# A change to a kernel

A Trainium2 kernel in raw Bass. Each change is traced through the code before it is run; then its result is given, and at the end why.

## The inputs

From the reference program:

~~~python
D_MODEL = 1024
BATCH = 1
SEQ = 256
DEPTH = 2
GRID_W = 64
CTX_LEN = 256
EPS = 1e-6
ROPE_THETA = 10000.0
Q_BLOCK = 128
FOURIER_WIDTH = D_MODEL // 4
FOURIER_GROUPS = 4
FOURIER_GROUP_DIM = FOURIER_WIDTH // FOURIER_GROUPS
DIFF_WIDTH = D_MODEL - FOURIER_WIDTH
DIFF_HEAD_DIM = 64
DIFF_V_DIM = 2 * DIFF_HEAD_DIM
DIFF_HEADS = DIFF_WIDTH // DIFF_V_DIM
IN_WIDTH_EVEN = 3 * DIFF_WIDTH + FOURIER_WIDTH
ATTN_SCALE = DIFF_HEAD_DIM ** -0.5
LAMBDA_STD = 0.1
CONV_WIDTH = 31
D_FF = -(-8 * D_MODEL // (3 * 256)) * 256
HEAD_DIM = 64
CONV_CH = 256
CONV_WIDTH_2 = 3
HGRN_HEADS = 4
HGRN_DK = 64
HGRN_DV = 64
HGRN_QK = HGRN_HEADS * HGRN_DK
HGRN_WIDTH = HGRN_HEADS * HGRN_DV
CHUNK = 64
FOX_HEADS = 8
FOX_WIDTH = FOX_HEADS * HEAD_DIM
MIX_WIDTH = CONV_CH + HGRN_WIDTH + FOX_WIDTH
MIX_IN_SIZES = (CONV_CH, CONV_CH, CONV_CH,
                HGRN_QK, HGRN_QK, HGRN_WIDTH, HGRN_WIDTH,
                FOX_WIDTH, FOX_WIDTH, FOX_WIDTH, FOX_HEADS)
D_FF_2 = 2816
def setup_inputs(seed=0):
    out = dict(first_inputs(seed))
    for name, value in second_inputs(seed + 1).items():
        if name != "x":
            out[name + "_2"] = value
    return out
def setup_inputs(seed=0):
    import zlib
    import numpy as np
    out = dict(_drawn_inputs(seed))
    spreads = {}
    factors = {'ev_lambda_q2': 8.0,
     'od_pw1_b': 6.774,
     'od_dw_b': 3.988,
     'od_ln_b': 5.133,
     'od_pw2_b': 3.319,
     'ffn1_norm_2': 3.728,
     'hgrn_out_gain_2': 7.802,
     'fox_q_gain_2': 8.0,
     'fox_k_gain_2': 8.0,
     'ffn2_norm_2': 5.632}
    for name, (base, spread) in spreads.items():
        noise = np.random.default_rng([zlib.crc32(name.encode()), seed]).standard_normal(out[name].shape)
        drawn = base * np.exp(spread * noise) if base else spread * noise
        out[name] = __import__('jax').numpy.asarray(drawn.astype(out[name].dtype))
    for name, factor in factors.items():
        out[name] = (out[name] * factor).astype(out[name].dtype)
    return out
~~~

## The kernel

This version passes the check below. Parts that the changes do not touch are left out, as marked.

~~~python
from contextlib import ExitStack
import numpy as np
import concourse.bass as bass
from concourse import mybir
F32 = mybir.dt.float32
F32R = mybir.dt.float32r
U8 = mybir.dt.uint8
ALU = mybir.AluOpType
ACT = mybir.ActivationFunctionType
AX = mybir.AxisListType
P = 128
D = 1024
KD = D // P
T = 2
S = T * P
FF = 2816
KF = FF // P
NC = KF // 2
HALF = 256
CH = 2 * HALF
SLAB = 2048
RING = 4
EPS = 1e-6
GRID_W, ROPE_THETA, HD = 64, 10000.0, 64
DW, FW = 768, 256
VD = 128
HEADS1 = DW // VD
LAMBDA_INIT = 0.8 - 0.6
TAPS = 31
FOX_H, HG_H = 8, 4
MIX_IN = 3336
# ... lines 32 to 38 stand in the diff
    "ln_rows": "ln_centred ln_mean ln_normed ln_rstd ln_var",
    "hg_gates": "hg_abs hg_1e hg_lf hg_b hg_q2t hg_k2t",
    "hg_levels": "hg_dec hg_tail hg_q hg_q1 hg_q2",
# ... lines 42 to 44 left out
    "fox_statistics": "fox_s fox_max fox_inv",
    "modulations": "mods modc",
# ... lines 47 to 53 stand in the diff
    "fox_squares": "fox_sq fox_std",
    "ln_squares": "ln_silu ln_sq ln_std",
}
SEMAPHORE = {mark: sem for sem, marks in SHARED.items() for mark in marks.split()}
class Counts:
    def __init__(self, nc, ctx, known):
        self.nc, self.ctx, self.known = nc, ctx, known
        self.sems, self.n, self.table = {}, {}, {}
    def sem(self, name):
        name = SEMAPHORE.get(name, name)
        if name not in self.sems:
            self.sems[name] = self.ctx.enter_context(self.nc.semaphore(name))
        return self.sems[name]
    def up(self, name, key=0, step=1):
        assert (name, key) not in self.table, (name, key)
        shared = SEMAPHORE.get(name, name)
        self.n[shared] = self.n.get(shared, 0) + step
        self.table[name, key] = self.n[shared]
        return self.sem(name), step
    def at(self, name, key=0):
        return self.sem(name), 1 if self.known is None else self.known[name, key]
def row_tiles(w):
    return w.rearrange("(k p) n -> p k n", p=P)
def weight_slabs(A):
    slabs, first, dense = [], {}, []
    def add(parts, split=True):
        slabs.append((len(dense) if split else None, parts))
        if split:
            dense.append(len(slabs) - 1)
    def up_slab(wa, ca, wb, cb, half):
        va, vb = row_tiles(wa), row_tiles(wb)
        ks = slice(4 * half, 4 * half + 4)
        def parts(slot):
# ... lines 87 to 126 stand in the diff
    for mod in (2, 3, 4, 5):
        for s in range(4):
            ada(1, mod, s)
    down("down2", A["od_pw2_w"][0, :, :])
    chunks("up2", NC, A["ffn_w1"][1, :, :], 0, A["ffn_w3"][1, :, :], 0)
    down("down3", A["ffn_w2"][1, :, :])
    p = 3
    for l in range(2):
        for kind in ("ffn1", "mix", "ffn2"):
# ... lines 136 to 142 stand in the diff
                w = A[f"{kind}_w_in_2"][l, :, :]
                chunks(f"up{p}", NC, w, 0, w, FF)
                p += 1
                down(f"down{p}", A[f"{kind}_w_out_2"][l, :, :])
    return slabs, first, dense
COLS5 = [(0, HALF), (512, 2304), (768, 1024), (1280, 1536), (1792, 2048)]
DOWN0 = (3, 0, 1, 2)
# ... lines 150 to 152 left out
DOWNS = [(4, 0), (NC, 1), (4, 0), (NC, 1), (NC, None), (4, None), (NC, None), (NC, None), (4, None), (NC, None)]
SHIFTED = {0: (0, 2), 1: (1, 0), 2: (1, 2)}
# ... lines 155 to 166 left out
def program(nc, A, out, known):
    ctx = ExitStack()
    with ctx:
        counts = Counts(nc, ctx, known)
        up, at = counts.up, counts.at
        used_bytes = [-(-nc.sbuf_base // 32) * 32]
        def tile_at(name, shape, offset, dt=F32):
            return nc.alloc_sbuf_tensor_at(name, list(shape), dt, offset=offset)
        def place(name, shape, dt=F32, bytes_=4):
# ... lines 176 to 179 left out
        raw = [place(f"raw{r}", [P, SLAB]) for r in range(RING)]
        hi = [place(f"hi{r}", [P, SLAB], F32R) for r in range(RING)]
        lo = [place(f"lo{r}", [P, SLAB], F32R) for r in range(RING)]
        X = place("X", [P, T, D])
# ... lines 184 to 187 left out
        XN = place("XN", [P, T, D])
# ... lines 189 to 196 left out
        COLS = place("COLS", [P, A["cols"].shape[1]])
        CS = place("CS", [P, KD, 32])
        MODS = place("MODS", [P, 2, 4, KD])
        MODC = place("MODC", [P, 2, KD])
# ... lines 201 to 205 left out
        ST = place("ST", [P, 64])
        SUM = place("SUM", [P, P + 2])
        SUBG = place("SUBG", [P, 8])
        LAM = place("LAM", [P, 8])
        SS = place("SS", [P, T, 8])
        assert used_bytes[0] <= nc.sbuf_usable_end, used_bytes[0]
        bank = [ctx.enter_context(nc.psum_tensor(f"bank{b}", [P, 512], F32)) for b in range(8)]
        acc = [[bank[4 + 2 * t + n] for n in range(2)] for t in range(T)]
        tok = [slice(t * P, (t + 1) * P) for t in range(T)]
        ROW = tile_at("ROW", [P, D], gate_at + 8192)
# ... lines 216 to 227 left out
        CX = tile_at("CX", [P, T, D], ht_at + 36864)
        QT = tile_at("QT", [P, HEADS1, S], ht_at + 36864)
        ROPE = tile_at("ROPE", [P, T, 2, 32], ht_at + 43008)
        LQ = tile_at("LQ", [P, 4, HD], ht_at + 43520)
        KT = [tile_at(f"KT{i}", [P, 2, 2 * S], (gate_at + 4096, tmp_at + 12288, row_at)[i]) for i in range(3)]
# ... lines 233 to 241 left out
        DWW = tile_at("DWW", [P, KD, 32], ht_at + 37888)
# ... lines 243 to 246 left out
        UM = tile_at("UM", [P, T, MIX_IN - FOX_H], ht_at)
# ... lines 248 to 261 left out
        CU = tile_at("CU", [P, T, HALF], gate_at + 4096)
        CUT = tile_at("CUT", [P, 2, S + 4], gate_at + 6144)
        CBT = tile_at("CBT", [P, 2, S], gate_at + 8256)
# ... lines 265 to 278 left out
        vec = A["vec"]
        def col(name, n=KD):
            return COLS[:, vec[name]:vec[name] + n]
        slabs, first, dense = weight_slabs(A)
        quarter_at = {g: key[1:] for key, g in first.items() if key[0] == "ada"}
        o_cx, o_cb, o_cc, o_hq, o_hf, o_hv, o_hg, o_fq, o_fk, o_fv = 0, 256, 512, 768, 1024, 1280, 1536, 1792, 2304, 2816
        def tensor_engine(pe):
# ... lines 286 to 293 left out
            def half_chunk(d, half, groups, signal=True):
                r = ready(d)
                for k in range(4):
                    kk = 4 * half + k
                    wh, wl = hi[r][:, k * CH:(k + 1) * CH], lo[r][:, k * CH:(k + 1) * CH]
# ... lines 299 to 302 left out
                return last
            def ada_slab(l, mod, s, b):
# ... lines 305 to 323 stand in the diff
                pe.matmul(b[:, :], SUM[0:99, 0:P], ROW[0:99, h * 512:(h + 1) * 512], start=True,
                          stop=True).then_inc(*up("gate_sum", (l, mod, h)))
# ... lines 326 to 334 left out
            for s in range(4):
                ada_slab(0, 0, s, bank[s // 2])
            pe.wait_ge(*at("small_in", 1))
            pe.wait_ge(*at("xn_in", (0, 1)))
            columns_of("x_turned", XN, (4, 5, 6, 7), KD)
# ... lines 340 to 348 stand in the diff
                for h in range(2):
                    for t in range(T):
                        last = pe.transpose(b[:, h * S + t * P:h * S + (t + 1) * P], src[:, t, o + h * P:o + (h + 1) * P],
# ... lines 352 to 354 left out
            N = len(units)
            scored = ((4, 5), (0, 1))
            def diff_scores(u):
                h, t = units[u]
                if u >= 2:
                    pe.wait_ge(*at("diff_exp", (u - 2, 1)))
                for c in range(2):
                    cs = slice(c * HD, (c + 1) * HD)
                    last = pe.matmul(bank[scored[u % 2][c]][:, :], QT[cs, h, tok[t]], KT[h // 2][cs, h % 2, :], start=True,
                                     stop=True)
                last.then_inc(*up("diff_scored", u))
# ... lines 366 to 397 left out
            for c in (2, 3, 4):
# ... lines 399 to 404 left out
                else:
                    pe.wait_ge(*at("row", (0, c - 1, 1)))
# ... lines 407 to 430 left out
                pe.wait_ge(*at("row", (0, c, 0)))
# ... lines 432 to 482 left out
            def turn_pair(i, b):
                pe.wait_ge(*at("diff_normed", i))
# ... lines 485 to 488 left out
                last.then_inc(*up("o_turned", i))
            for u in range(N):
# ... lines 491 to 503 stand in the diff
                    pe.wait_ge(*at("o_full", 3))
                    turn_pair(0, bank[7])
# ... lines 506 to 508 left out
            diff_values(N - 1)
            def turn(p, t):
                rows = XN if p in SHIFTED else X
                if p in SHIFTED:
                    pe.wait_ge(*at("normed", (p, t)))
# ... lines 514 to 523 left out
            def down(p, xh, xl, late, order=None, before=None):
                nslab, d = DOWNS[p][0], first[f"down{p}"]
                order = order or range(nslab)
# ... lines 527 to 837 left out
            def conv3(l):
                yield
                for n in range(2):
# ... lines 841 to 845 left out
                    for k in range(2):
                        for t in range(T):
                            src = CU[:, t, k * P:(k + 1) * P] if n == 0 else UM[:, t, o_cb + k * P:o_cb + (k + 1) * P]
# ... lines 849 to 901 left out
        def scalar_engine(act):
            def split(d):
                if d >= len(dense):
                    return
                g, r = dense[d], d % RING
                act.wait_ge(*at(f"landed{g % RING}", (g, 1)))
                if d >= RING:
                    act.wait_ge(*at("used", d - RING))
                act.activation(hi[r][:, :], raw[g % RING][:, :], ACT.Copy).then_inc(*up("hi", d))
            def ada_row(l, mod, h, b):
                if h == 0 and (l, mod) != (0, 0):
# ... lines 913 to 915 left out
                    else:
                        act.wait_ge(*at("ada_turned", before))
                act.wait_ge(*at("ada_used", (l, mod, 2 * h + 1)))
                act.activation(ROW[0:98, h * CH:(h + 1) * CH], b[0:98, :], ACT.Copy).then_inc(*up("row", (l, mod, h)))
            def gate_bias(l, mod):
                act.dma_start(ROW[98:99, :], A["ada_b"][l:l + 1, mod * D:(mod + 1) * D]).then_inc(*up("bias", (l, mod), 16))
# ... lines 922 to 924 left out
            def high(name, i, dst, src, made):
                act.wait_ge(*made)
                act.activation(dst, src, ACT.Copy).then_inc(*up(name, i))
            act.dma_start(COLS[:, :], A["cols"]).then_inc(*up("cols_in", 0, 16))
# ... lines 929 to 935 stand in the diff
            junk = FULL[:, 0:4, :].rearrange("p k s -> p (k s)")
            def squares(n, src, loaded):
                act.wait_ge(*at(loaded))
# ... lines 939 to 950 stand in the diff
                if i % 2 == 0:
# ... lines 952 to 957 stand in the diff
            act.wait_ge(*at("ada_turned", (0, 1)))
            gate_bias(0, 2)
            d = first["w_in"]
            def from_x(c):
                a, b2 = COLS5[c]
                b = bank[2] if c == 1 else bank[0]
                act.wait_ge(*(at("used", d + 2 * c + 1) if c < 2 else at("x_pass", c)))
                if c == 1:
                    act.activation(UROW[:, 0, a:a + HALF], b[:, 0:HALF], ACT.Copy)
                    last = act.activation(UROW[:, 0, b2:b2 + HALF], b[:, HALF:CH], ACT.Copy)
                else:
                    last = act.activation(UROW[:, 0, a:a + CH], b[:, :], ACT.Copy)
                last.then_inc(*up("uc_act", (c, "x")))
            def from_ctx(c):
                o = COLS5[c][0] - DW
                act.wait_ge(*at("used", d + 2 * c + 1))
                act.activation(CROW[:, 0, o:o + CH], bank[2][:, :], ACT.Copy).then_inc(*up("uc_act", (c, "c")))
            def heads(n, b):
                i = (n - 3) // 2
                dst, scale = (QT[:, 2 * n:2 * n + 2, :], HD ** -0.5) if n < 3 else                     (KT[i][:, :, S:2 * S], 1.0) if n % 2 else (KT[i][:, :, 0:S], 1.0)
                act.wait_ge(*at("heads_turned", n))
                act.activation(dst, b[:, :].rearrange("p (h s) -> p h s", h=2), ACT.Copy,
                               scale=scale).then_inc(*up("heads_act", n))
            from_x(0)
# ... lines 982 to 985 left out
            act.wait_ge(*at("c_turned", 3))
            act.dma_start(ROPE[:, :, :, :], A["rope"]).then_inc(*up("rope_in", 0, 16))
# ... lines 988 to 1023 stand in the diff
            def diff_softmax(u):
                j = u % 2
                st = ST[:, 8 * j:8 * j + 8]
                act.wait_ge(*at("diff_max", (u, 1)))
                if u >= 2:
                    act.wait_ge(*at("diff_turned", u - 2))
                for c, pb in ((0, P0[j]), (1, P1[j])):
                    act.activation(pb[:, :], bank[scored[j][c]][:, :], ACT.Exp, bias=st[:, c:c + 1],
                                   accum_out=st[:, 4 + c:5 + c]).then_inc(*up("diff_exp", (u, c)))
# ... lines 1033 to 1039 left out
            def diff_values(u):
                h, t = units[u]
                act.wait_ge(*at("diff_out", u))
                if u >= 1:
                    act.wait_ge(*at("diff_sq", u - 1))
                act.activation(OSQ[:, :], OROW[:, t, h * P:(h + 1) * P], ACT.Square,
                               accum_out=SS[:, t, h:h + 1]).then_inc(*up("diff_sq", u))
# ... lines 1047 to 1055 stand in the diff
                    act.wait_ge(*at("four_t", step))
                    act.activation(U1[:, step, :], b[:, :], ACT.Copy).then_inc(*up("four_u", step))
                elif step == 2:
                    act.wait_ge(*at("four_c"))
                    act.activation(ZT[:, :, :], b[:, :].rearrange("p (m s) -> p m s", m=2), ACT.Copy).then_inc(*up("four_z"))
            def o_high(i):
# ... lines 1062 to 1067 stand in the diff
            for g in range(4):
                o = (g % 2) * HD
                act.dma_start(WB[o:o + HD, g // 2, o:o + HD], A["ev_fourier_w"][0, g, :, :]).then_inc(*up("four_w", g, 16))
            for u in range(N):
                if u + 1 < N:
                    diff_softmax(u + 1)
                diff_turn(u)
                if 1 <= u <= 3:
# ... lines 1076 to 1087 stand in the diff
            o_high(2)
            split(d + 12)
            split(d + 13)
            def rows(p, t):
                if p != 3 and p not in SHIFTED:
                    return
                st = ST[:, 2 + t:3 + t] if p == 3 else ST[:, t:t + 1]
                act.wait_ge(*at("added", (p, t)))
                act.activation(XN[:, t, :], X[:, t, :], ACT.Square, accum_out=st).then_inc(*up("sq", (p, t)))
                act.wait_ge(*at("var", (p, t)))
                act.activation(st, st, ACT.Sqrt).then_inc(*up("std", (p, t)))
# ... lines 1099 to 1102 left out
            def down(p, late):
                nslab, d = DOWNS[p][0], first[f"down{p}"]
                for s in range(nslab - 3):
                    if late is not None and s == 0:
                        late()
                    split(d + s + RING)
                rows(p, 0)
                if p < 9:
                    turn(p, 0)
                split(d + nslab - 3 + RING)
                split(d + nslab - 2 + RING)
                rows(p, 1)
            def first_chunk(p):
# ... lines 1116 to 1118 left out
                if p not in SHIFTED:
                    for t in range(T):
                        act.activation(XN[:, t, :], X[:, t, :], ACT.Square,
                                       accum_out=ST[:, t:t + 1]).then_inc(*up("sq2", (p, t)))
                    act.wait_ge(*at("var2", p))
                    act.activation(ST[:, 0:T], ST[:, 0:T], ACT.Sqrt).then_inc(*up("std2", p))
                split(d + RING)
            def ffn(p):
# ... lines 1127 to 1139 left out
                for c in range(NC):
                    if c == 0:
                        first_chunk(p)
                        if p not in SHIFTED:
                            act.wait_ge(*at("rstd2", p))
# ... lines 1145 to 1152 left out
                    for t in range(T):
                        act.activation(SG[:, t, :], bank[2 * (c % 2) + t][:, 0:HALF], ACT.Silu,
                                       scale=1.0 if p in SHIFTED else ST[:, t:t + 1]).then_inc(*up("gated_ffn", (f, c, t)))
                    split(d + 2 * c + 1 + RING)
                if p == 2:
                    act.wait_ge(*at("added", (p, 1)))
                    act.dma_start(GATE[:, 0, :], A["final_g"].partition_broadcast(P)).then_inc(*up("final_in", 0, 16))
# ... lines 1160 to 1198 left out
            def build(i):
                if i < len(TAP_GROUPS):
                    if i >= 4:
                        act.wait_ge(*at("tapped", (i - 4, len(TAP_GROUPS[i - 4]) - 1)))
                    for n, (k, j) in enumerate(TAP_GROUPS[i]):
                        act.activation(DIAG[i % 4][:, n, :], IDENT[:, :], ACT.Identity,
                                       scale=DWW[:, k, j:j + 1]).then_inc(*up("diag", (i, n)))
# ... lines 1206 to 1209 left out
            for i, taps in enumerate(TAP_GROUPS):
                jobs(2)
                for n, (k, j) in enumerate(taps):
                    if j == TAPS - 1:
                        act.wait_ge(*at("tapped", (i, n)))
                        act.activation(CV[:, k, :], bank[k % 4][:, 0:S], ACT.Identity,
                                       bias=col("od_dw_b")[:, k:k + 1]).then_inc(*up("conv_act", k))
# ... lines 1217 to 1227 left out
            for t in range(T):
                act.wait_ge(*at("ln_normed", t))
                for k in range(KD):
                    last = act.activation(FULL[:, k, tok[t]], CV[:, k, tok[t]], ACT.Silu, scale=col("od_ln_g")[:, k:k + 1],
                                          bias=col("od_ln_b")[:, k:k + 1])
# ... lines 1233 to 1297 left out
            def fox(l):
                N = FOX_H * T
# ... lines 1300 to 1336 left out
            def conv3(l):
                yield
                for n in range(2):
                    act.wait_ge(*at("c3_rows", (l, n)))
                    act.wait_ge(*at("c3_pad"))
                    dst = (CUT[:, :, 2:2 + S], CBT[:, :, :])[n]
# ... lines 1343 to 1346 left out
            def mix(p):
                l, d = MIXES[p], first[f"up{p}"]
                jobs = background([fox_decay(l), hgrn_decay(l)])
                for c in range(6):
                    if c == 0:
                        first_chunk(p)
                        act.wait_ge(*at("rstd2", p))
# ... lines 1354 to 1357 left out
                    act.activation(UM[:, 0, c * CH:(c + 1) * CH], bank[2 * (c % 2)][:, :], ACT.Identity,
                                   scale=ST[:, 0:1]).then_inc(*up("um_act", (l, c)))
# ... lines 1360 to 1366 left out
                act.activation(UM[:, 0, 6 * CH:6 * CH + HALF], bank[0][:, 0:HALF], ACT.Identity,
                               scale=ST[:, 0:1]).then_inc(*up("um_act", (l, 6)))
# ... lines 1369 to 1376 left out
            for l in range(2):
                if l == 0:
                    act.wait_ge(*at("lb_diff"))
                    act.activation(LB[:, 3:5, :], LB[:, 1:3, :], ACT.Exp).then_inc(*up("lb_exp"))
# ... lines 1381 to 1383 left out
        def vector_engine(dve):
            def split(d):
                if d >= len(dense):
                    return
                g, r = dense[d], d % RING
                dve.wait_ge(*at(f"landed{g % RING}", (g, 1)))
                if d >= RING:
                    dve.wait_ge(*at("used", d - RING))
                dve.wait_ge(*at("hi", d))
                dve.tensor_tensor(lo[r][:, :], raw[g % RING][:, :], hi[r][:, :].bitcast(F32), ALU.subtract).then_inc(*up("lo", d))
            def ada_mods(l, mod, b):
                n = (0, 1, None, 2, 3)[mod]
                sums = b[:, 0:2 * KD].rearrange("p (k c) -> p k c", c=2)
# ... lines 1397 to 1403 stand in the diff
                    gain = col(f"mix{l}" if n == 1 else f"ffn{l}")
# ... lines 1405 to 1414 stand in the diff
            def columns_of(name, banks, n, gains, shifts, h, l, k0=0, key=lambda i: i, between=None):
                for i in range(n // 2):
                    b = bank[banks[i % len(banks)]]
                    dve.wait_ge(*at(f"{name}_turned", key(i)))
                    for k in (2 * i, 2 * i + 1):
                        src = b[:, (k % 2) * S:(k % 2 + 1) * S]
                        if shifts is not None:
                            m = dve.tensor_scalar(FULL[:, k, :], src, gains[:, k:k + 1], shifts[:, k:k + 1], ALU.mult, ALU.add)
                        else:
                            m = dve.tensor_copy(FULL[:, k, :], src)
                        m.then_inc(*up(f"{name}_full", key(k)))
                    if between is not None:
# ... lines 1427 to 1449 stand in the diff
                b = bank[3] if c == 1 else bank[1]
                dve.wait_ge(*(at("used", d + 2 * c + 1) if c < 2 else at("x_pass", c)))
                if c == 1:
                    dve.tensor_copy(UROW[:, 1, a:a + HALF], b[:, 0:HALF])
                    last = dve.tensor_copy(UROW[:, 1, b2:b2 + HALF], b[:, HALF:CH])
                else:
                    last = dve.tensor_copy(UROW[:, 1, a:a + CH], b[:, :])
                last.then_inc(*up("uc_dve", (c, "x")))
            def from_ctx(c):
                o = COLS5[c][0] - DW
                dve.wait_ge(*at("used", d + 2 * c + 1))
                dve.tensor_copy(CROW[:, 1, o:o + CH], bank[3][:, :]).then_inc(*up("uc_dve", (c, "c")))
            def rotate(c, cc):
                part = UROW[:, :, cc:cc + HALF].rearrange("p t (h x d) -> p t h x d", h=4, x=2)
                x1, x2 = part[:, :, :, 0, :], part[:, :, :, 1, :]
                cos = ROPE[:, :, 0:1, :].broadcast_to([P, T, 4, 32])
                sin = ROPE[:, :, 1:2, :].broadcast_to([P, T, 4, 32])
                dve.wait_ge(*at("uc_act", (c, "x")))
                dve.wait_ge(*at("uc_dve", (c, "x")))
                if cc:
                    dve.wait_ge(*at("roped", cc - HALF))
                else:
                    dve.wait_ge(*at("rope_in"))
                for dst, u, v in ((TURNED[0], x1, cos), (TURNED[1], x2, sin), (TURNED[2], x1, sin), (TURNED[3], x2, cos)):
                    last = dve.tensor_tensor(dst[:, :, :, :], u, v, ALU.mult)
                last.then_inc(*up("rope_part", cc))
# ... lines 1476 to 1481 stand in the diff
            dve.wait_ge(*at("modc", (1, 1)))
            dve.wait_ge(*at("x_lo", 3))
            columns_of("c", (4, 5, 6, 7), KD, MODC[:, 1, :], MODC[:, 0, :], CTXh, CTXl)
# ... lines 1485 to 1518 stand in the diff
            def diff_softmax(u):
                j = u % 2
                st = ST[:, 8 * j:8 * j + 8]
                dve.wait_ge(*at("diff_scored", u))
                for c in range(2):
                    dve.tensor_reduce(st[:, c:c + 1], bank[scored[j][c]][:, :], AX.X, ALU.max,
                                      negate=True).then_inc(*up("diff_max", (u, c)))
            def diff_combine(u):
                j = u % 2
                st = ST[:, 8 * j:8 * j + 8]
# ... lines 1529 to 1531 left out
                dve.reciprocal(st[:, 6:8], st[:, 4:6]).then_inc(*up("diff_inv", u))
                dve.wait_ge(*at("diff_inv", u))
                dve.tensor_scalar(st[:, 2:3], st[:, 7:8], st[:, 4:5], LAM[:, 4:5], ALU.mult, ALU.mult).then_inc(*up("diff_rel", u))
                dve.wait_ge(*at("diff_rel", u))
                dve.scalar_tensor_tensor(out=P0[j][:, :], in0=P1[j][:, :], scalar=st[:, 2:3], in1=P0[j][:, :], op0=ALU.mult,
                                         op1=ALU.add).then_inc(*up("diff_mixed", u))
            def diff_values(u):
                h, t = units[u]
                dve.wait_ge(*at("diff_valued", u))
                dve.tensor_scalar(OROW[:, t, h * P:(h + 1) * P], bank[3][:, 0:P], ST[:, 8 * (u % 2) + 6:8 * (u % 2) + 7], None,
# ... lines 1542 to 1547 stand in the diff
            def pair_full(i, b):
                if i:
                    dve.wait_ge(*at("o_lo", i - 1))
                dve.wait_ge(*at("o_turned", i))
                dve.tensor_scalar(OT[:, 0:2, :], b[:, :].rearrange("p (k s) -> p k s", k=2), SUBG[:, 0:1], None,
                                  ALU.mult).then_inc(*up("o_full", i))
            def o_low(i):
                k = 2 if i == 3 else 0
                ks = slice(2 * i, 2 * i + 2)
# ... lines 1557 to 1569 stand in the diff
                    dve.wait_ge(*at("four_g"))
                    dve.tensor_copy(OT[:, 2:4, :], bank[7][:, :].rearrange("p (m s) -> p m s", m=2)).then_inc(*up("o_full", 3))
                    pair_norm(0)
                if u == 7:
                    o_low(3)
                    pair_full(0, bank[7])
# ... lines 1576 to 1583 stand in the diff
            o_low(2)
            split(d + 12)
            split(d + 13)
            def residual(p, t):
# ... lines 1588 to 1590 left out
                else:
                    dve.wait_ge(*at("used", first[f"down{p}"] + DOWNS[p][0] - 1))
                for n in range(2):
                    cols = slice(n * 512, n * 512 + 512)
                    src = acc[t][n][:, :]
                    if gate is None:
                        half = 0.5 if DOWNS[p][0] == NC else 1.0
                        last = dve.scalar_tensor_tensor(out=X[:, t, cols], in0=src, scalar=half, in1=X[:, t, cols],
                                                        op0=ALU.mult, op1=ALU.add)
                    else:
                        if p == 2:
                            dve.tensor_tensor(XN[:, t, cols], src, B2[:, cols], ALU.add).then_inc(*up("down_bias", (t, n)))
                            dve.wait_ge(*at("down_bias", (t, n)))
                            src = XN[:, t, cols]
# ... lines 1605 to 1610 left out
            def rows(p, t):
# ... lines 1612 to 1614 left out
                st = ST[:, 2 + t:3 + t] if p == 3 else ST[:, t:t + 1]
                dve.wait_ge(*at("sq", (p, t)))
                dve.tensor_scalar(st, st, 1.0 / D, EPS, ALU.mult, ALU.add).then_inc(*up("var", (p, t)))
                dve.wait_ge(*at("std", (p, t)))
                dve.reciprocal(st, st).then_inc(*up("rstd", (p, t)))
                dve.wait_ge(*at("rstd", (p, t)))
# ... lines 1621 to 1623 left out
                else:
                    dve.tensor_scalar(XN[:, t, :], X[:, t, :], st, None, ALU.mult).then_inc(*up("normed", (p, t)))
# ... lines 1626 to 1644 left out
            def down(p, late):
                nslab, d = DOWNS[p][0], first[f"down{p}"]
                for s in range(nslab - 3):
                    if late is not None and s == 0:
                        late()
                    split(d + s + RING)
                rows(p, 0)
                if p < 9:
                    turn(p, 0)
                split(d + nslab - 3 + RING)
                split(d + nslab - 2 + RING)
                rows(p, 1)
            def first_chunk(p):
# ... lines 1658 to 1660 left out
                if p not in SHIFTED:
                    dve.wait_ge(*at("sq2", (p, 1)))
                    dve.tensor_scalar(ST[:, 0:T], ST[:, 0:T], 1.0 / D, EPS, ALU.mult, ALU.add).then_inc(*up("var2", p))
# ... lines 1664 to 1666 left out
            def ffn(p, during=None):
                f, d = FFNS[p], first[f"up{p}"]
                def turn_chunk(c, b):
                    src = b[:, :].rearrange("p (k s) -> p k s", k=2)
# ... lines 1671 to 2120 left out
    scale = 1.0 / np.sqrt(S * HD)
# ... lines 2122 to 2132 left out
    row = np.repeat(np.arange(rows, dtype=np.float32), GRID_W)
    colm = np.tile(np.arange(GRID_W, dtype=np.float32), rows)
    half = HD // 2
# ... lines 2136 to 2147 left out
    parts, vec, n = [], {}, 0
    def add(name, a):
        nonlocal n
        a = np.asarray(a).reshape(-1, P)
        parts.append(a)
        vec[name] = n
        n += a.shape[0]
# ... lines 2155 to 2175 left out
    small, vec = columns(inputs)
# ... lines 2177 to 2188 left out
~~~

## The check

Each version is built for the chip and then run in the instruction-level simulator with its race detector on. The run must end, and the outputs must be finite and agree with the reference within bounds. A version can fail by a data race, a semaphore race, a deadlock, NaN or inf, wrong values, a read of memory that it has not written, or a refusal by the build. The simulator fills memory that was never written with NaN and refuses most reads of bytes that still belong to an earlier tile.

## Change 1, to the kernel above

~~~diff
--- before.py
+++ after.py
@@ -32,7 +32,8 @@
 LEVELS = (64, 32, 16, 8, 4, 2, 1)
 SHARED = {
     "lambdas": "lam_prod lam_sum lam_a lam subg",
-    "row_scales": "var_in rstd_in var rstd var2 rstd2",
+    "row_scales": "rstd_in var rstd var2 rstd2",
+    "diff_scales": "diff_rstd diff_normed",
     "diff_statistics": "diff_max diff_inv diff_rel diff_mixed",
     "rotated": "rope_part roped",
     "bounds": "lb lb_diff lb_max",
@@ -47,7 +48,7 @@
     "down_parts": "down_bias down_gated",
     "row_squares": "sq sq2 sq_in std std2",
     "exponents": "lam_exp lb_exp",
-    "diff_squares": "diff_sq diff_log diff_rstd",
+    "diff_squares": "diff_sq diff_std",
     "hg_logs": "hg_e hg_ln hg_sig hg_z",
     "hg_squares": "hg_rows hg_sq hg_std hg_silu",
     "fox_logs": "fox_e fox_ln",
@@ -87,40 +88,59 @@
             v = slot[:, :].rearrange("p (k n) -> p k n", k=4)
             return [(v[:, :, 0:HALF], va[:, ks, ca:ca + HALF]), (v[:, :, HALF:CH], vb[:, ks, cb:cb + HALF])]
         add(parts)
-    def down(name, w, order=None):
+    def down_slab(w, s):
+        def parts(slot):
+            d = slot[:, :].rearrange("p (k n) -> p k n", k=2)
+            return [(d[:, k, :], w[(2 * s + k) * P:(2 * s + k + 1) * P, :]) for k in range(2)]
+        add(parts)
+    def down(name, w):
         first[name] = len(dense)
-        for s in order or range(w.shape[0] // (2 * P)):
-            def parts(slot, s=s):
-                d = slot[:, :].rearrange("p (k n) -> p k n", k=2)
-                return [(d[:, k, :], w[(2 * s + k) * P:(2 * s + k + 1) * P, :]) for k in range(2)]
-            add(parts)
-    def wide_slab(w, c0, split):
+        for s in range(w.shape[0] // (2 * P)):
+            down_slab(w, s)
+    def wide_slab(w, c0):
         v = row_tiles(w)
         def parts(slot):
             d = slot[:, :].rearrange("p (k n) -> p k n", k=KD)
             return [(d[:, 4 * h:4 * h + 4, :], v[:, 4 * h:4 * h + 4, c0:c0 + HALF]) for h in range(2)]
-        add(parts, split)
+        add(parts)
     def ada(l, mod, s):
         first["ada", l, mod, s] = len(slabs)
-        wide_slab(A["ada_w"][l, :, :], mod * D + s * HALF, False)
+        v, c0, k0 = row_tiles(A["ada_w"][l, :, :]), mod * D + s // 2 * CH, 4 * (s % 2)
+        def parts(slot):
+            d = slot[:, :].rearrange("p (k n) -> p k n", k=4)
+            return [(d[:, 2 * h:2 * h + 2, :], v[:, k0 + 2 * h:k0 + 2 * h + 2, c0:c0 + CH]) for h in range(2)]
+        add(parts, False)
     def chunks(name, n, wa, ca, wb, cb, width=HALF, after=None):
         first[name] = len(dense)
         for c in range(n):
             for half in range(2):
                 up_slab(wa, ca + c * width, wb, cb + c * width, half)
-            for unit in after[c] if after else ():
-                ada(*unit)
+                if after and half == 0 and c:
+                    for unit in after[c - 1]:
+                        ada(*unit)
+    def in_slab(c, half):
+        w, (a, b) = A["ev_w_in"][0, :, :], COLS5[c]
+        up_slab(w, a, w, b, half)
     for mod in range(2):
         for s in range(4):
             ada(0, mod, s)
     first["w_in"] = len(dense)
-    for c, (a, b) in enumerate(COLS5):
+    for c in range(3):
         for half in range(2):
-            up_slab(A["ev_w_in"][0, :, :], a, A["ev_w_in"][0, :, :], b, half)
-        if c >= 2:
-            for s in range(4):
-                ada(0, c, s)
-    down("down0", A["ev_w_out"][0, :, :], DOWN0)
+            in_slab(c, half)
+    w_out = A["ev_w_out"][0, :, :]
+    first["down0"] = first["w_in"] + 10
+    for c in (2, 3, 4):
+        ada(0, c, 0)
+        for half in range(2):
+            ada(0, c, 1 + half)
+            if c < 4:
+                in_slab(c + 1, half)
+            else:
+                down_slab(w_out, DOWN0[half])
+        ada(0, c, 3)
+    for s in DOWN0[2:]:
+        down_slab(w_out, s)
     chunks("up0", NC, A["ffn_w1"][0, :, :], 0, A["ffn_w3"][0, :, :], 0, after=FFN_ADA)
     down("down1", A["ffn_w2"][0, :, :])
     chunks("up1", 4, A["od_pw1_w"][0, :, :], 0, A["od_pw1_w"][0, :, :], D)
@@ -136,7 +156,7 @@
             if kind == "mix":
                 w = A["w_mix_in_2"][l, :, :]
                 chunks(f"up{p}", 6, w, 0, w, HALF, CH)
-                wide_slab(w, 3072, True)
+                wide_slab(w, 3072)
                 p += 1
                 down(f"down{p}", A["w_mix_out_2"][l, :, :])
             else:
@@ -305,19 +325,20 @@
                 g = first["ada", l, mod, s]
                 r = g % RING
                 pe.wait_ge(*at(f"landed{r}", (g, 1)))
-                w = raw[r][:, :].rearrange("p (k n) -> p k n", k=KD)
-                half = slice((s % 2) * HALF, (s % 2 + 1) * HALF)
-                for k in range(KD):
-                    o = 32 * (k % 4)
-                    last = pe.matmul(b[o:o + 32, half], CS[:, k, :], w[:, k, :], start=(k < 4), stop=(k >= 4),
-                                     tile_position=(0, o))
+                w = raw[r][:, :].rearrange("p (k n) -> p k n", k=4)
+                for k in range(4):
+                    o = 32 * k
+                    last = pe.matmul(b[o:o + 32, :], CS[:, 4 * (s % 2) + k, :], w[:, k, :], start=(s % 2 == 0),
+                                     stop=(s % 2 == 1), tile_position=(0, o))
                 last.then_inc(*up("ada_used", (l, mod, s)))
-            def ada_turn(l, mod, b):
-                pe.wait_ge(*at("row", (l, mod, 1)))
-                for k in range(KD):
-                    last = pe.matmul(b[:, 2 * k:2 * k + 2], ROW[0:98, k * P:(k + 1) * P], SUM[0:98, P:P + 2], start=True,
-                                     stop=True)
-                last.then_inc(*up("ada_turned", (l, mod)))
+            def ada_turn(l, mod, b, halves=(0, 1)):
+                for h in halves:
+                    pe.wait_ge(*at("row", (l, mod, h)))
+                    for k in range(4 * h, 4 * h + 4):
+                        last = pe.matmul(b[:, 2 * k:2 * k + 2], ROW[0:98, k * P:(k + 1) * P], SUM[0:98, P:P + 2], start=True,
+                                         stop=True)
+                if halves[-1] == 1:
+                    last.then_inc(*up("ada_turned", (l, mod)))
             def ada_gate(l, mod, h, b):
                 pe.wait_ge(*at("row", (l, mod, 1)))
                 pe.wait_ge(*at("bias", (l, mod)))
@@ -340,9 +361,10 @@
             for s in range(2):
                 ada_slab(0, 1, s, bank[2])
             ada_turn(0, 0, bank[0])
-            for s in range(2, 4):
-                ada_slab(0, 1, s, bank[3])
-            ada_turn(0, 1, bank[1])
+            ada_slab(0, 1, 2, bank[3])
+            ada_turn(0, 1, bank[1], (0,))
+            ada_slab(0, 1, 3, bank[3])
+            ada_turn(0, 1, bank[1], (1,))
             def heads(n, b):
                 src, o = (UROW, n * HALF) if n < 3 else (CROW, (n - 3) // 2 * HALF) if n % 2 == 0 else \
                     (UROW, DW + (n - 3) // 2 * HALF)
@@ -491,13 +513,13 @@
                 if u == 1:
                     pe.wait_ge(*at("uc_act", (4, "c")))
                     pe.wait_ge(*at("uc_dve", (4, "c")))
+                if u + 2 < N:
+                    diff_scores(u + 2)
                 diff_turn(u)
                 if u == 0:
                     ada_turn(0, 4, bank[7])
                 if u >= 1:
                     diff_values(u - 1)
-                if u + 2 < N:
-                    diff_scores(u + 2)
                 if 1 <= u <= 4:
                     four(u - 1)
                 if u == 6:
@@ -929,7 +951,6 @@
             act.dma_start(SUM[:, :], A["sum"]).then_inc(*up("small_in", 0, 16))
             act.dma_start(IDENT[:, :], A["ident"]).then_inc(*up("small_in", 1, 16))
             act.dma_start(X[:, :, :], A["x"][0, :, :].rearrange("(t p) d -> p t d", p=P)).then_inc(*up("x_in", 0, 16))
-            act.dma_start(CX[:, :, :], A["ctx"][0, :, :].rearrange("(t p) d -> p t d", p=P)).then_inc(*up("cx_in", 0, 16))
             act.wait_ge(*at("cols_in"))
             act.wait_ge(*at("cs_zero"))
             act.activation(CS[:, :, 0:2], col("c", 2 * KD).rearrange("p (c k) -> p k c", c=2), ACT.Silu).then_inc(*up("cs"))
@@ -939,12 +960,14 @@
                 for t in range(T):
                     o = 2 * n + t
                     act.activation(junk, src[:, t, :], ACT.Square, accum_out=ST[:, o:o + 1]).then_inc(*up("sq_in", (n, t)))
-                    act.wait_ge(*at("var_in", (n, t)))
-                    act.activation(ST[:, o:o + 1], ST[:, o:o + 1], ACT.Sqrt).then_inc(*up("std_in", (n, t)))
+                    act.wait_ge(*at("sq_in", (n, t)))
+                    act.activation(ST[:, o:o + 1], ST[:, o:o + 1], ACT.Sqrt, scale=1.0 / D,
+                                   bias=col("eps", 1)).then_inc(*up("std_in", (n, t)))
             squares(0, X, "x_in")
             for h in range(2):
                 ada_row(0, 0, h, bank[h])
-            squares(1, CX, "cx_in")
+            act.wait_ge(*at("ada_used", (0, 1, 0)))
+            act.dma_start(CX[:, :, :], A["ctx"][0, :, :].rearrange("(t p) d -> p t d", p=P)).then_inc(*up("cx_in", 0, 16))
             for h in range(2):
                 ada_row(0, 1, h, bank[2 + h])
             for i in range(4):
@@ -952,6 +975,7 @@
                     split(i // 2)
                 high("x_hi", i, XTh[:, 2 * i:2 * i + 2, :], FULL[:, 2 * i:2 * i + 2, :], at("x_full", 2 * i + 1))
             split(2)
+            squares(1, CX, "cx_in")
             split(3)
             act.dma_start(DFT[:, :, :], A["dft"]).then_inc(*up("four_in", 0, 16))
             act.dma_start(CCM[:, :, :], A["ccm"]).then_inc(*up("four_in", 1, 16))
@@ -988,36 +1012,35 @@
             for n, name in enumerate(("ev_lambda_q1", "ev_lambda_k1", "ev_lambda_q2", "ev_lambda_k2")):
                 act.dma_start(LQ[:, n, :], A[name][0, :].partition_broadcast(P)).then_inc(*up("lam_in", n, 16))
             from_x(1)
-            split(d + 6)
-            split(d + 7)
-            act.wait_ge(*at("lam_sum", 1))
-            act.activation(LAM[:, 2:4], LAM[:, 0:2], ACT.Exp).then_inc(*up("lam_exp"))
             from_x(2)
             ada_row(0, 2, 0, bank[7])
+            split(d + 6)
             for n in (0, 1):
                 heads(n, bank[4 + n])
+            split(d + 7)
             act.wait_ge(*at("c_lo", 3))
             from_ctx(2)
             ada_row(0, 2, 1, bank[7])
             heads(2, bank[6])
-            split(d + 8)
-            split(d + 9)
             from_x(3)
             ada_gate(0, 2, 0, bank[6])
             ada_gate(0, 2, 1, bank[5])
             ada_row(0, 3, 0, bank[7])
+            split(d + 8)
             heads(3, bank[4])
             heads(4, bank[5])
+            split(d + 9)
             from_ctx(3)
             ada_row(0, 3, 1, bank[7])
-            split(d + 10)
-            split(d + 11)
             heads(5, bank[4])
             heads(6, bank[5])
+            act.wait_ge(*at("lam_sum", 1))
+            act.activation(LAM[:, 2:4], LAM[:, 0:2], ACT.Exp).then_inc(*up("lam_exp"))
             from_x(4)
             ada_row(0, 4, 0, bank[7])
             heads(7, bank[4])
             heads(8, bank[5])
+            split(d + 10)
             units = [(h, t) for h in range(HEADS1) for t in range(T)]
             N = len(units)
             scored = ((4, 5), (0, 1))
@@ -1047,9 +1070,7 @@
             def pair_norm(i):
                 ss = SS[:, :, 2 * i:2 * i + 2]
                 act.wait_ge(*at("diff_sq", 4 * i + 3))
-                act.activation(ss, ss, ACT.Ln, scale=1.0 / VD, bias=col("eps", 1)).then_inc(*up("diff_log", i))
-                act.wait_ge(*at("diff_log", i))
-                act.activation(ss, ss, ACT.Exp, scale=-0.5).then_inc(*up("diff_rstd", i))
+                act.activation(ss, ss, ACT.Sqrt, scale=1.0 / VD, bias=col("eps", 1)).then_inc(*up("diff_std", i))
             def four(step):
                 b = bank[7]
                 if step < 2:
@@ -1062,6 +1083,7 @@
                 k = 2 if i == 3 else 0
                 high("o_hi", i, XTh[:, 2 * i:2 * i + 2, :], OT[:, k:k + 2, :], at("o_full", i))
             diff_softmax(0)
+            split(d + 11)
             from_ctx(4)
             ada_row(0, 4, 1, bank[7])
             act.wait_ge(*at("wb_zero"))
@@ -1076,12 +1098,14 @@
                     four(u - 1)
                 if u >= 1:
                     diff_values(u - 1)
+                if u == 6:
+                    o_high(3)
                 if u in (4, 8):
                     pair_norm(u // 4 - 1)
-                if u == 6:
-                    o_high(3)
                 if u == 8:
                     o_high(0)
+                if u == N - 1:
+                    act.activation(LAM[:, 6:7], LAM[:, 2:3], ACT.Sqrt)
             diff_values(N - 1)
             pair_norm(2)
             o_high(1)
@@ -1397,7 +1421,7 @@
                 o = vec[f"ada_b{l}"] + mod * KD
                 bias = COLS[:, o:o + KD]
                 dve.wait_ge(*at("ada_turned", (l, mod)))
-                if l == 0 and n < 2:
+                if l == 0 and n == 0:
                     dve.tensor_tensor(MODC[:, n, :], sums[:, :, 1], bias, ALU.add).then_inc(*up("modc", (n, 0)))
                 dve.tensor_tensor(MODS[:, l, n, :], sums[:, :, 0], bias, ALU.add).then_inc(*up("mods", (l, n, 0)))
                 if n % 2:
@@ -1405,10 +1429,13 @@
                     dve.wait_ge(*at("mods", (l, n, 0)))
                     dve.scalar_tensor_tensor(out=MODS[:, l, n, :], in0=MODS[:, l, n, :], scalar=1.0, in1=gain, op0=ALU.add,
                                              op1=ALU.mult).then_inc(*up("mods", (l, n, 1)))
-                    if l == 0 and n == 1:
-                        dve.wait_ge(*at("modc", (1, 0)))
-                        dve.scalar_tensor_tensor(out=MODC[:, 1, :], in0=MODC[:, 1, :], scalar=1.0, in1=gain, op0=ALU.add,
-                                                 op1=ALU.mult).then_inc(*up("modc", (1, 1)))
+            def context_mods():
+                o = vec["ada_b0"] + KD
+                sums = bank[1][:, 0:2 * KD].rearrange("p (k c) -> p k c", c=2)
+                dve.tensor_tensor(MODC[:, 1, :], sums[:, :, 1], COLS[:, o:o + KD], ALU.add).then_inc(*up("modc", (1, 0)))
+                dve.wait_ge(*at("modc", (1, 0)))
+                dve.scalar_tensor_tensor(out=MODC[:, 1, :], in0=MODC[:, 1, :], scalar=1.0, in1=col("mix0"), op0=ALU.add,
+                                         op1=ALU.mult).then_inc(*up("modc", (1, 1)))
             def low(name, i, dst, src, h, made):
                 dve.wait_ge(*made)
                 dve.tensor_tensor(dst, src, h.bitcast(F32), ALU.subtract).then_inc(*up(name, i))
@@ -1427,23 +1454,24 @@
                         between(i)
                     ks = slice(k0 + 2 * i, k0 + 2 * i + 2)
                     low(f"{name}_lo", key(i), l[:, ks, :], FULL[:, 2 * i:2 * i + 2, :], h[:, ks, :], at(f"{name}_hi", key(i)))
-            for n, (src, dst, loaded) in enumerate(((X, XN, "x_in"), (CX, CX, "cx_in"))):
+            def normed(n, src, dst, loaded):
                 for t in range(T):
                     st = ST[:, 2 * n + t:2 * n + t + 1]
-                    dve.wait_ge(*at("sq_in", (n, t)))
-                    dve.tensor_scalar(st, st, 1.0 / D, EPS, ALU.mult, ALU.add).then_inc(*up("var_in", (n, t)))
                     dve.wait_ge(*at("std_in", (n, t)))
                     dve.reciprocal(st, st).then_inc(*up("rstd_in", (n, t)))
                     dve.wait_ge(*at(loaded))
                     dve.wait_ge(*at("rstd_in", (n, t)))
                     dve.tensor_scalar(dst[:, t, :], src[:, t, :], st, None, ALU.mult).then_inc(*up("xn_in", (n, t)))
+            normed(0, X, XN, "x_in")
             ada_mods(0, 0, bank[0])
             ada_mods(0, 1, bank[1])
             dve.wait_ge(*at("mods", (0, 1, 1)))
             columns_of("x", (4, 5, 6, 7), KD, MODS[:, 0, 1, :], MODS[:, 0, 0, :], XTh, XTl,
                        between=lambda i: split(i // 2) if i % 2 == 0 else None)
             split(2)
+            normed(1, CX, CX, "cx_in")
             split(3)
+            context_mods()
             d = first["w_in"]
             def from_x(c):
                 a, b2 = COLS5[c]
@@ -1476,6 +1504,19 @@
                 dve.wait_ge(*at("rope_part", cc))
                 dve.tensor_tensor(x1, TURNED[0][:, :, :, :], TURNED[1][:, :, :, :], ALU.subtract)
                 dve.tensor_tensor(x2, TURNED[2][:, :, :, :], TURNED[3][:, :, :, :], ALU.add).then_inc(*up("roped", cc))
+            def lambda_sums():
+                dve.wait_ge(*at("lam_in", 3))
+                for n in range(2):
+                    dve.tensor_tensor(LQ[:, 2 * n, :], LQ[:, 2 * n, :], LQ[:, 2 * n + 1, :], ALU.mult).then_inc(*up("lam_prod", n))
+                dve.wait_ge(*at("lam_prod", 1))
+                for n in range(2):
+                    dve.tensor_reduce(LAM[:, n:n + 1], LQ[:, 2 * n, :], AX.X, ALU.add).then_inc(*up("lam_sum", n))
+            def factor():
+                dve.wait_ge(*at("lam_exp"))
+                dve.tensor_scalar(LAM[:, 5:6], LAM[:, 3:4], LAMBDA_INIT, None, ALU.subtract).then_inc(*up("lam_a"))
+                dve.wait_ge(*at("lam_a"))
+                dve.tensor_tensor(LAM[:, 4:5], LAM[:, 5:6], LAM[:, 2:3], ALU.subtract).then_inc(*up("lam"))
+                dve.tensor_scalar(SUBG[:, 0:1], col("subln", 1), 1.0 - LAMBDA_INIT, None, ALU.mult).then_inc(*up("subg"))
             from_x(0)
             split(d + 4)
             split(d + 5)
@@ -1485,34 +1526,24 @@
             rotate(0, 0)
             rotate(0, 256)
             from_x(1)
+            rotate(1, 512)
+            lambda_sums()
+            from_x(2)
             split(d + 6)
+            rotate(2, 768)
             split(d + 7)
-            rotate(1, 512)
-            dve.wait_ge(*at("lam_in", 3))
-            for n in range(2):
-                dve.tensor_tensor(LQ[:, 2 * n, :], LQ[:, 2 * n, :], LQ[:, 2 * n + 1, :], ALU.mult).then_inc(*up("lam_prod", n))
-            dve.wait_ge(*at("lam_prod", 1))
-            for n in range(2):
-                dve.tensor_reduce(LAM[:, n:n + 1], LQ[:, 2 * n, :], AX.X, ALU.add).then_inc(*up("lam_sum", n))
-            from_x(2)
-            rotate(2, 768)
             rotate(2, 1024)
             dve.wait_ge(*at("c_lo", 3))
             from_ctx(2)
+            from_x(3)
             split(d + 8)
+            rotate(3, 1280)
             split(d + 9)
-            dve.wait_ge(*at("lam_exp"))
-            dve.tensor_scalar(LAM[:, 5:6], LAM[:, 3:4], LAMBDA_INIT, None, ALU.subtract).then_inc(*up("lam_a"))
-            dve.wait_ge(*at("lam_a"))
-            dve.tensor_tensor(LAM[:, 4:5], LAM[:, 5:6], LAM[:, 2:3], ALU.subtract).then_inc(*up("lam"))
-            dve.tensor_scalar(SUBG[:, 0:1], col("subln", 1), 1.0 - LAMBDA_INIT, None, ALU.mult).then_inc(*up("subg"))
-            from_x(3)
-            rotate(3, 1280)
             from_ctx(3)
+            ada_mods(0, 3, bank[6])
+            factor()
+            from_x(4)
             split(d + 10)
-            split(d + 11)
-            ada_mods(0, 3, bank[6])
-            from_x(4)
             units = [(h, t) for h in range(HEADS1) for t in range(T)]
             N = len(units)
             scored = ((4, 5), (0, 1))
@@ -1542,6 +1573,8 @@
                                   ALU.mult).then_inc(*up("diff_out", u))
             def pair_norm(i):
                 ss = SS[:, :, 2 * i:2 * i + 2]
+                dve.wait_ge(*at("diff_std", i))
+                dve.reciprocal(ss, ss).then_inc(*up("diff_rstd", i))
                 dve.wait_ge(*at("diff_rstd", i))
                 ov = OROW[:, :, 2 * i * P:(2 * i + 2) * P].rearrange("p t (h d) -> p t h d", h=2)
                 dve.tensor_tensor(ov, ov, ss.unsqueeze(3).broadcast_to([P, T, 2, VD]), ALU.mult).then_inc(*up("diff_normed", i))
@@ -1557,13 +1590,15 @@
                 low("o_lo", i, XTl[:, ks, :], OT[:, k:k + 2, :], XTh[:, ks, :], at("o_hi", i))
             dve.wait_ge(*at("lam"))
             diff_softmax(0)
+            split(d + 11)
             from_ctx(4)
+            diff_softmax(1)
             for u in range(N):
-                if u + 1 < N:
-                    diff_softmax(u + 1)
                 diff_combine(u)
                 if u == 0:
                     ada_mods(0, 4, bank[7])
+                if u + 2 < N:
+                    diff_softmax(u + 2)
                 if u >= 1:
                     diff_values(u - 1)
                 if u == 5:
@@ -1576,8 +1611,9 @@
                 if u == 9:
                     o_low(0)
                     pair_norm(1)
+                if u == N - 1:
+                    pair_full(1, bank[7])
             diff_values(N - 1)
-            pair_full(1, bank[7])
             pair_norm(2)
             o_low(1)
             pair_full(2, bank[0])
~~~

### Trace

1. Hunks in order.
- SHARED: `var_in` is dropped. `diff_rstd` moves from `diff_squares` to the new `diff_scales` with `diff_normed`. `diff_log` becomes `diff_std`.
- Weight stream: `ada` slabs become 4 row tiles by 512 columns, and those of (0,2) to (0,4) are interleaved more finely between dense slabs.
- PE: `ada_slab` and `ada_turn` follow the new layout. The (0,1) turn into `bank[1]` is split in halves, and `diff_scores(u + 2)` moves ahead of `diff_turn(u)`.
- ACT: the CX load and `squares(1, ...)` move later, the variance is folded into Sqrt, splits and `lam_exp` move, and `pair_norm` uses Sqrt.
- DVE: the `MODC[:, 1, :]` work leaves `ada_mods` for `context_mods`. `normed` is split in two, the lambda code moves, `diff_softmax(u + 2)` is issued earlier, and `pair_full(1)` moves into the last trip.

2. Is the new ada layout consistent? A slot holds 2048 words, which is 4 x 512. For s=0, mod 1, columns 1024:1536 and row tiles 0 to 3 are loaded; s=1 takes tiles 4 to 7 of the same columns. PE uses `CS[:, 4 * (s % 2) + k, :]`, with output partitions 32k. `start` is set at s=0 and `stop` at s=1. Each quadrant sees one start and then one add, over all 512 columns, so the accumulation is legal. s=2 restarts the bank. For (0,1) that is `bank[3]`, separate from `bank[2]`. For the later mods one `bank[7]` is reused; the printed `pe.wait_ge(*at("row", (0, c, 0)))` exists, but its position among the left-out lines cannot be confirmed.

3. Does the split turn read finished rows? `ada_turn(0, 1, bank[1], (0,))` waits for row (0,1,0) and reads ROW columns 0:512. The second half waits for row (0,1,1), covers k=4..7 and signals `ada_turned`. Default calls do both halves and signal once.

4. Does the slab order still match its consumers? Chunks 0, 1 and 2 give dense 0..5. Then ada(0,2,0), ada(0,2,1), dense 6, ada(0,2,2), dense 7, ada(0,2,3) follow, and mods 3 and 4 continue likewise. The mod 4 group carries DOWN0's first two slabs as dense 10 and 11, and `first["down0"]` is 10. The numbers agree. The landed semaphore is taken by ring slot from g, and the issuing loop is left out.

5. Do the shared semaphores keep one writer? `diff_rstd` and `diff_normed` are both DVE increments, and `diff_sq` and `diff_std` are both ACT. In `row_scales` the remaining DVE marks stay together while `std_in` is ACT's. Each of these semaphores has one engine.

6. Moved squares: `junk` is `FULL[:, 0:4, :]`, and `squares(1)` now runs after the x columns. Could ACT overwrite FULL while DVE still takes x_lo? ACT has waited x_hi 3's `x_full` 7. DVE issues that after low(0), low(1) and low(2), and the VectorE queue is strict FIFO; low(1) also lies behind several later DVE instructions that waited for their own producers. The outstanding low(3) reads `FULL[:, 6:8]`, outside 0:4. DVE's later c_full writes FULL only after `std_in` (1,1), hence after both squares. This overlap closes by indices.

7. CX load: it waits `ada_used` (0,1,0) and writes 8192 bytes at ht_at+36864. ROPE at +43008 and LQ at +43520 lie inside it, but those loads follow `c_turned` 3. QT ends at 43008 (6 x 256 x 4 = 6144 bytes), so it does not touch LQ. `normed(1)` waits `std_in` and `cx_in`.

8. Sqrt with `scale=1.0 / D` and `bias=col("eps", 1)` reads COLS after ACT's own `cols_in` wait. `ST` is written by the square's accumulator and then waited through `sq_in`; the reciprocal waits `std_in`. The same pattern holds for `pair_norm`: `diff_sq`, Sqrt, `diff_std`, reciprocal, `diff_rstd`, product. The extra `LAM[:, 6:7]` write touches a column with no printed reader.

9. `context_mods` reads `bank[1][:, 0:2 * KD]`. What keeps that bank alive? Before, `ada_mods(0, 1, bank[1])` made the read ahead of `columns_of("x", ...)`, so every `x_full` and `x_lo` stood after it on DVE. PE's wait for the x columns therefore covered it. Now DVE's order is `ada_mods(0, 1, bank[1])`, the x columns with splits 0 and 1, `split(2)`, `normed(1, ...)`, `split(3)`, `context_mods()`, and then `from_x(0)`.

10. Who next writes bank[1]? DVE's `from_x(0)` takes `b = bank[3] if c == 1 else bank[1]` after `at("used", d + 1)`, with d = 0. So PE's chunk 0 leaves its t=1 result across all 512 columns of `bank[1]`, with dense slabs 0 and 1. Its data needs are x_hi and x_lo up to 3 and hi/lo of slabs 0 and 1. DVE supplies the lows, and has waited for ACT's highs, before `split(2)`. Nothing in that set includes `modc` (1,0).

11. Could the context path order it? A wait for `xn_in` (1,1) before the CX transposes would be met before `split(3)`, hence before the read. A wait for lo 3 is also met before it. A wait for `c_full` cannot precede chunk 0, since DVE issues `columns_of("c", ...)` after `from_x(0)`, which waits on used 1. An explicit PE wait on `modc` would close it. PE lines 366 to 397 are left out, so such a wait cannot be excluded. The diff adds none, and the earlier order did not need one, x_lo having covered the read.

12. The consequence on a schedule: DVE may sit in `normed(1)` waiting for the late CX load while PE, with x_lo 3 and slab 0 ready, issues its `start` matmul into `bank[1]`. The ada sums are then lost, and MODC takes projection values. The PSUM page of the Trainium skill says that a TensorE write beside a VectorE access on one bank and quadrant must be semaphore-guarded, because the hardware does not arbitrate. The detector would meet an unordered write and read before the outputs are compared.

13. Earlier scores: at u=0, `diff_scores(2)` waits `diff_exp` (0,1), then writes banks 4 and 5. ACT's exp(0) followed DVE's maxima, so both readers are done. At a middle u=4, scores(6) waits exp (4,1). At the end, u=9 issues scores(11), and u=10 and 11 issue none. DVE: softmax 0 and 1, combine(0), softmax(2), combine(1), softmax(3), values(0). Softmax(2) writes only st columns 0 and 1, while values(0) reads column 6; combine(2) comes after values(0). ACT's exp(2) waits `diff_turned` 0, which PE issues after scores(2), so no cycle appears.

14. Lambda: ACT waits `lam_sum` 1 after heads 6, and DVE has produced it before `from_x(2)`. `factor` waits `lam_exp` after `ada_mods(0, 3, ...)`; its PE turn does not need `lam`. `split(d + 11)` on both engines waits for used 7, already consumed. `pair_full(1, bank[7])` in trip 11 waits `o_lo` 0, made in trip 9; the PE turn for it is left out.

15. Weighing: the one printed fault is the late `bank[1]` read in `context_mods`, unordered against PE's chunk 0. It depends on no unseen PE wait for `modc`. The next effect would be wrong context modulation, but the race is met first. The forecast is a data race on PSUM bank 1.

Verdict before the run: it fails with a data race (chance of passing: 27 in 100).

### Result

The version failed with a data race.

~~~text
PsumBankConflict: PSUM bank conflict (core 0): DVE READ(bank1) and the earlier PE WRITE(bank1) both use PSUM bank 1, partitions 0-31, and nothing orders them: the earlier instruction is PE instruction #112 and engine DVE is only synchronized with PE instructions through #64.
Prior Instruction I-304 :  PE Matmult out=[dt.float32@bank1_set:[[512, 128], [1, 512]]] in=[dt.float32r@hi1_54_set+1536:[[2048, 128], [1, 512]], dt.float32r@XTl_63_set+1920:[[2048, 128], [1, 128]]] start_tensor_calc=False stop_tensor_calc=True tile_size=(128, 128) tile_position=(0, 0)  update:S[used]++1
Current Instruction I-11340 : DVE TensorTensor out=[dt.float32@MODC_73_set+8:[[16, 128], [1, 8]]] in=[dt.float32@bank1_set+1:[[512, 128], [2, 8]], dt.float32@COLS_70_set+150:[[238, 128], [1, 8]]] op=AluOpType.add  update:S[modulations]++1
~~~

## Trying a fix

Steps 9 to 12 name this fault: DVE's `MODC[:, 1, :]` add, I-11340, reads `bank1` although DVE is synchronized with PE only through #64, while chunk 0's matmul, PE #112 (I-304), already wrote that bank. The narrowed `n == 0` set it off.

~~~diff
--- before.py
+++ after.py
@@ -1422,5 +1422,5 @@
                 bias = COLS[:, o:o + KD]
                 dve.wait_ge(*at("ada_turned", (l, mod)))
-                if l == 0 and n == 0:
+                if l == 0 and n < 2:
                     dve.tensor_tensor(MODC[:, n, :], sums[:, :, 1], bias, ALU.add).then_inc(*up("modc", (n, 0)))
                 dve.tensor_tensor(MODS[:, l, n, :], sums[:, :, 0], bias, ALU.add).then_inc(*up("mods", (l, n, 0)))
@@ -1431,7 +1431,4 @@
                                              op1=ALU.mult).then_inc(*up("mods", (l, n, 1)))
             def context_mods():
-                o = vec["ada_b0"] + KD
-                sums = bank[1][:, 0:2 * KD].rearrange("p (k c) -> p k c", c=2)
-                dve.tensor_tensor(MODC[:, 1, :], sums[:, :, 1], COLS[:, o:o + KD], ALU.add).then_inc(*up("modc", (1, 0)))
                 dve.wait_ge(*at("modc", (1, 0)))
                 dve.scalar_tensor_tensor(out=MODC[:, 1, :], in0=MODC[:, 1, :], scalar=1.0, in1=col("mix0"), op0=ALU.add,
~~~

Both reads of `bank[1]` again precede the x columns on DVE, whose results PE needs for chunk 0; only the product, which touches no PSUM, stays in `context_mods`. The `modc` and `mods` marks keep one writer, DVE, with one increment each. The main risk is a later fault that the first hid: the moved splits, `diff_scores` or the `pair_full(1, bank[7])` read, which rest partly on left-out lines. Chance of passing: 72 in 100.

The patched version failed with a data race.

~~~text
PsumBankConflict: PSUM bank conflict (core 0): PE WRITE(bank7) and the earlier Activation READ(bank7) both use PSUM bank 7, partitions 0-31, and nothing orders them: the earlier instruction is Activation instruction #75 and engine PE is only synchronized with Activation instructions through #73. Two engines may not access one 2048-byte PSUM bank within the same 32-partition quadrant at the same time, reads included and whether or not their bytes overlap (here partitions 0-97 on Activation and 0-127 on PE): the bank is one single-ported RAM per partition and the hardware does not arbitrate. On trn2 the NEFF runs to completion and NRT reports TRAINIUM_NC_ERROR_TYPE_PSUM_COLLISION (NRT_EXEC_COMPLETED_WITH_ERR, code 1004), a colliding read can return corrupted data and a colliding Activation or DVE write is mostly dropped; measured for every pairing of a PE write, an Activation read or write and a DVE read or write in one block, clean across quadrants and across banks. Order the two with a semaphore wait, or put them on different banks. (neuron-cc's scheduler fences such pairs, in a pass
~~~

### A second try, on top of the first

The first fault is gone; another that it hid now shows. PE's write covers partitions 0-127 and ACT's read, #75, covers 0-97, which fits `ada_row(0, 4, 1, bank[7])` reading `b[0:98, :]`. Changed `ada_turn(0, 4, bank[7])` writes its first half once `row` (0,4,0) is met, while row (0,4,1) is read out of that same bank. PE's #73 is likely `split(d + 11)`, known through DVE's `diff_mixed` 0; `from_ctx(4)` is then #74 and the row #75. The wait inside `for h in halves` set it off. PE must wait for the last requested row before any write. Doing so in `ada_turn` also covers left-out default calls, while (0,1) keeps its separate halves, safe because its rows lie in `bank[2]` and `bank[3]`.

~~~diff
--- before.py
+++ after.py
@@ -333,6 +333,6 @@
                 last.then_inc(*up("ada_used", (l, mod, s)))
             def ada_turn(l, mod, b, halves=(0, 1)):
+                pe.wait_ge(*at("row", (l, mod, halves[-1])))
                 for h in halves:
-                    pe.wait_ge(*at("row", (l, mod, h)))
                     for k in range(4 * h, 4 * h + 4):
                         last = pe.matmul(b[:, 2 * k:2 * k + 2], ROW[0:98, k * P:(k + 1) * P], SUM[0:98, P:P + 2], start=True,
~~~

A default turn again waits for row 1 before its first write, as it did before the change; row 0 precedes it on ACT, so both ROW halves are finished. PE already needed that row within the same call and issued nothing that ACT needs between, so no new deadlock is expected. The risk is a third fault in later moved code, such as `pair_full(1, bank[7])` or the early scores. Chance of passing: 77 in 100.

The patched version passed the check.

The passing run confirms both patches together; the patched version was not run on a chip. They cure both faults: the reads of `bank[1]` again precede the x columns, and a default turn writes only after both rows are copied. What is given up is the head start of the first half in default calls, also where no row shares the bank, as in `bank[6]`. Calling `context_mods()` before the x columns would also mend the first (not run), so the late call set that fault off, not the narrowed `n == 0` by itself. In the second message #73 and #75 are both Activation instructions; as printed it names no lines, so placing them rests partly on left-out code and on the passing run.

## Why change 1 failed

The deciding rule is in the conflict messages and in the Trainium skill's PSUM page: two engines on one bank and quadrant must be ordered by a semaphore, even where their bytes differ. For a turn this means that finished ROW data is not enough: the bank that the turn writes must be free of ACT's reads too. Before the change the wait for row 1 gave both.

On a chip, depending on timing, a collision by the skill page raises an error and mostly gives the reader wrong data, and a read of `bank[1]` after the matmul gets projection values in place of the modulation sums (not run).

The trace in hindsight. Steps 9 to 12 decided the first fault. The result settles step 11's open doubt: no PE wait for `modc` in the left-out lines orders the pair. Step 12's schedule agrees with the message, which names the PE write as the earlier of the two.

Step 3 asked only whether the turn reads finished rows, not whether ACT still reads the bank it writes, so step 15's "the one printed fault" is false: the default call into `bank[7]` was a second.

Step 6 was loose about the x lows, but its index argument holds: low(3) reads `FULL[:, 6:8]`, outside 0:4. Steps 2, 4 and 14 rested partly on left-out lines (the `bank[7]` row wait, the issuing loop, the `o_turned` turn); the patched version keeps those arrangements and passes.

To carry over. When a PSUM access, or a wait in front of it, is moved on its engine, find the other engines' accesses to that bank and quadrant and check that a wait still orders each pair; a wait that covered the old position may not cover the new one.
